# The first layer norm's gain and bias on the residual moved from GpSimd to VectorE, spread over the first half of the FFN loop

A Trainium2 kernel in raw Bass, reviewed for correctness before it was run.

## The reference

~~~python
import jax, jax.numpy as jnp
from jax import lax
import numpy as np
D_MODEL = 2048
BATCH = 1
SEQ = 256
DEPTH = 1
HEAD_DIM = 64
N_Q_HEADS = 32
N_KV_HEADS = 4
GROUP = N_Q_HEADS // N_KV_HEADS
WINDOW = 128
BLOCK = 128
D_ATTN = N_Q_HEADS * HEAD_DIM
D_KV = N_KV_HEADS * HEAD_DIM
D_RNN = 2560
N_RNN_BLOCKS = 16
RNN_BLOCK_W = D_RNN // N_RNN_BLOCKS
RNN_CONV_W = 4
LRU_C = 8.0
D_FF = 3 * D_MODEL
FFN_CONV_W = 3
LN_EPS = 1e-5
ALPHA = (2 * DEPTH) ** 0.25
BETA = (8 * DEPTH) ** -0.25
SPLIT_SIZES = (D_ATTN, D_KV, D_KV, D_RNN, D_RNN, 2 * D_MODEL)
SPLIT_POINTS = tuple(int(s) for s in np.cumsum(SPLIT_SIZES)[:-1])
D_IN = int(sum(SPLIT_SIZES))
V_START = D_ATTN + D_KV
kernel_name = "hybrid_swa_rglru_gated_merge_deepnorm"
def alibi_slopes(n_heads):
    h = np.arange(1, n_heads + 1, dtype=np.float32)
    return jnp.asarray(2.0 ** (-8.0 * h / n_heads), dtype=jnp.float32)
def layer_norm(x, g, b):
    x32 = x.astype(jnp.float32)
    mu = jnp.mean(x32, axis=-1, keepdims=True)
    var = jnp.mean(jnp.square(x32 - mu), axis=-1, keepdims=True)
    y = (x32 - mu) * lax.rsqrt(var + LN_EPS) * g.astype(jnp.float32) + b.astype(jnp.float32)
    return y.astype(x.dtype)
def causal_dwconv(x, w, b):
    width = w.shape[0]
    s = x.shape[1]
    xp = jnp.pad(x, ((0, 0), (width - 1, 0), (0, 0)))
    y = sum(xp[:, k:k + s] * w[k] for k in range(width))
    return y + b
def sliding_window_attention(q, k, v, sinks):
    bsz, s = q.shape[0], q.shape[1]
    nb = s // BLOCK
    qb = q.reshape(bsz, nb, BLOCK, N_KV_HEADS, GROUP, HEAD_DIM)
    def band(t):
        tb = t.reshape(bsz, nb, BLOCK, N_KV_HEADS, HEAD_DIM)
        prev = jnp.pad(tb, ((0, 0), (1, 0), (0, 0), (0, 0), (0, 0)))[:, :-1]
        return jnp.concatenate([prev, tb], axis=2)
    kb, vb = band(k), band(v)
    scores = jnp.einsum('bnqhgd,bnkhd->bhgnqk', qb, kb).astype(jnp.float32) * (HEAD_DIM ** -0.5)
    qi = jnp.arange(BLOCK)[:, None]
    kj = jnp.arange(2 * BLOCK)[None, :]
    dist = BLOCK + qi - kj
    blk = jnp.arange(nb)[:, None, None]
    key_pos = (blk - 1) * BLOCK + kj
    valid = (dist >= 0) & (dist < WINDOW) & (key_pos >= 0)
    slopes = alibi_slopes(N_Q_HEADS).reshape(N_KV_HEADS, GROUP, 1, 1, 1)
    scores = scores - slopes * dist.astype(jnp.float32)
    scores = jnp.where(valid, scores, -jnp.inf)
    sink = sinks.astype(jnp.float32).reshape(N_KV_HEADS, GROUP, 1, 1, 1)
    m = jnp.maximum(jnp.max(scores, axis=-1, keepdims=True), sink)
    p = jnp.exp(scores - m)
    denom = jnp.sum(p, axis=-1, keepdims=True) + jnp.exp(sink - m)
    p = (p / denom).astype(v.dtype)
    o = jnp.einsum('bhgnqk,bnkhd->bnqhgd', p, vb)
    return o.reshape(bsz, s, D_ATTN)
def rg_lru(x, w_a, b_a, w_i, b_i, lam):
    bsz, s, _ = x.shape
    xb = x.reshape(bsz, s, N_RNN_BLOCKS, RNN_BLOCK_W)
    r = jax.nn.sigmoid(jnp.einsum('bsnc,ncd->bsnd', xb, w_a).reshape(bsz, s, D_RNN) + b_a)
    i = jax.nn.sigmoid(jnp.einsum('bsnc,ncd->bsnd', xb, w_i).reshape(bsz, s, D_RNN) + b_i)
    log_a = -LRU_C * r.astype(jnp.float32) * jax.nn.softplus(-lam.astype(jnp.float32))
    a = jnp.exp(log_a)
    u = jnp.sqrt(-jnp.expm1(2.0 * log_a)) * (i * x).astype(jnp.float32)
    def combine(left, right):
        a_l, b_l = left
        a_r, b_r = right
        return a_l * a_r, a_r * b_l + b_r
    _, h = lax.associative_scan(combine, (a, u), axis=1)
    return h.astype(x.dtype)
def setup_inputs(seed: int = 0) -> dict:
    key = jax.random.key(seed)
    ks = jax.random.split(key, 24)
    f32 = jnp.float32
    L = DEPTH
    nrm = lambda k, shape, scale: jax.random.normal(k, shape, f32) * scale
    x = jax.random.normal(ks[0], (BATCH, SEQ, D_MODEL), f32)
    w_in = nrm(ks[1], (L, D_MODEL, D_IN), D_MODEL ** -0.5)
    w_in = w_in.at[:, :, V_START:V_START + D_KV].multiply(BETA)
    b_gate = nrm(ks[2], (L, 2 * D_MODEL), 0.1)
    rnn_conv_w = nrm(ks[3], (L, RNN_CONV_W, D_RNN), RNN_CONV_W ** -0.5)
    rnn_conv_b = nrm(ks[4], (L, D_RNN), 0.02)
    lru_wa = nrm(ks[5], (L, N_RNN_BLOCKS, RNN_BLOCK_W, RNN_BLOCK_W), RNN_BLOCK_W ** -0.5)
    lru_ba = nrm(ks[6], (L, D_RNN), 0.02)
    lru_wi = nrm(ks[7], (L, N_RNN_BLOCKS, RNN_BLOCK_W, RNN_BLOCK_W), RNN_BLOCK_W ** -0.5)
    lru_bi = nrm(ks[8], (L, D_RNN), 0.02)
    a_c = jax.random.uniform(ks[9], (L, D_RNN), f32, minval=0.9, maxval=0.999)
    a0 = a_c ** (1.0 / LRU_C)
    lru_lambda = jnp.log(a0) - jnp.log1p(-a0)
    attn_sinks = nrm(ks[10], (L, N_Q_HEADS), 0.5)
    w_attn_proj = nrm(ks[11], (L, D_ATTN, D_MODEL), BETA * D_ATTN ** -0.5)
    w_rnn_proj = nrm(ks[12], (L, D_RNN, D_MODEL), BETA * D_RNN ** -0.5)
    w_out = nrm(ks[13], (L, D_MODEL, D_MODEL), BETA * D_MODEL ** -0.5)
    ln1_g = 1.0 + nrm(ks[14], (L, D_MODEL), 0.02)
    ln1_b = nrm(ks[15], (L, D_MODEL), 0.02)
    ffn_w_up = nrm(ks[16], (L, D_MODEL, D_FF), D_MODEL ** -0.5)
    ffn_w_gate = nrm(ks[17], (L, D_MODEL, D_FF), D_MODEL ** -0.5)
    ffn_conv_w = nrm(ks[18], (L, FFN_CONV_W, D_FF), FFN_CONV_W ** -0.5)
    ffn_conv_b = nrm(ks[19], (L, D_FF), 0.02)
    ffn_w_down = nrm(ks[20], (L, D_FF, D_MODEL), BETA * D_FF ** -0.5)
    ln2_g = 1.0 + nrm(ks[21], (L, D_MODEL), 0.02)
    ln2_b = nrm(ks[22], (L, D_MODEL), 0.02)
    return {"x": x, "w_in": w_in, "b_gate": b_gate, "rnn_conv_w": rnn_conv_w,
            "rnn_conv_b": rnn_conv_b, "lru_wa": lru_wa, "lru_ba": lru_ba, "lru_wi": lru_wi,
            "lru_bi": lru_bi, "lru_lambda": lru_lambda, "attn_sinks": attn_sinks,
            "w_attn_proj": w_attn_proj, "w_rnn_proj": w_rnn_proj, "w_out": w_out,
            "ln1_g": ln1_g, "ln1_b": ln1_b, "ffn_w_up": ffn_w_up, "ffn_w_gate": ffn_w_gate,
            "ffn_conv_w": ffn_conv_w, "ffn_conv_b": ffn_conv_b, "ffn_w_down": ffn_w_down,
            "ln2_g": ln2_g, "ln2_b": ln2_b}
def reference(x, w_in, b_gate, rnn_conv_w, rnn_conv_b, lru_wa, lru_ba, lru_wi, lru_bi,
              lru_lambda, attn_sinks, w_attn_proj, w_rnn_proj, w_out, ln1_g, ln1_b,
              ffn_w_up, ffn_w_gate, ffn_conv_w, ffn_conv_b, ffn_w_down, ln2_g, ln2_b):
    bsz, s, _ = x.shape
    for l in range(DEPTH):
        proj = x @ w_in[l]
        q, k, v, rx, ry, gl = jnp.split(proj, SPLIT_POINTS, axis=-1)
        q = q.reshape(bsz, s, N_Q_HEADS, HEAD_DIM)
        k = k.reshape(bsz, s, N_KV_HEADS, HEAD_DIM)
        v = v.reshape(bsz, s, N_KV_HEADS, HEAD_DIM)
        y_attn = sliding_window_attention(q, k, v, attn_sinks[l]) @ w_attn_proj[l]
        rx = causal_dwconv(rx, rnn_conv_w[l], rnn_conv_b[l])
        hr = rg_lru(rx, lru_wa[l], lru_ba[l], lru_wi[l], lru_bi[l], lru_lambda[l])
        y_rnn = (hr * jax.nn.gelu(ry, approximate=True)) @ w_rnn_proj[l]
        g_attn, g_rnn = jnp.split(jax.nn.sigmoid(gl + b_gate[l]), 2, axis=-1)
        mix = (g_attn * y_attn + g_rnn * y_rnn) @ w_out[l]
        x = layer_norm(ALPHA * x + mix, ln1_g[l], ln1_b[l])
        up = x @ ffn_w_up[l]
        gate = causal_dwconv(x @ ffn_w_gate[l], ffn_conv_w[l], ffn_conv_b[l])
        f = (jax.nn.gelu(gate, approximate=True) * up) @ ffn_w_down[l]
        x = layer_norm(ALPHA * x + f, ln2_g[l], ln2_b[l])
    return x
_drawn_inputs = setup_inputs
def setup_inputs(seed=0):
    import zlib
    import numpy as np
    out = dict(_drawn_inputs(seed))
    spreads = {}
    factors = {'b_gate': 51.72,
     'rnn_conv_b': 53.4,
     'lru_wa': 29.688,
     'lru_ba': 64.0,
     'lru_bi': 64.0,
     'lru_lambda': 27.528,
     'attn_sinks': 28.187,
     'ffn_conv_b': 8.0,
     'ln2_g': 7.645,
     'ln2_b': 7.817,
     'rnn_conv_w': 8.0,
     'lru_wi': 8.0,
     'w_rnn_proj': 8.0}
    for name, (base, spread) in spreads.items():
        noise = np.random.default_rng([zlib.crc32(name.encode()), seed]).standard_normal(out[name].shape)
        drawn = base * np.exp(spread * noise) if base else spread * noise
        out[name] = __import__('jax').numpy.asarray(drawn.astype(out[name].dtype))
    for name, factor in factors.items():
        out[name] = (out[name] * factor).astype(out[name].dtype)
    return out
~~~

## The kernel before

This version passed the check below.

Parts that the change does not touch are left out, as marked.

~~~python
from contextlib import ExitStack
import concourse.bass as bass
from concourse import mybir
F32 = mybir.dt.float32
F32R = mybir.dt.float32r
ACT = mybir.ActivationFunctionType
ALU = mybir.AluOpType
AX = mybir.AxisListType
P = 128
T = 256
TOK = T // P
D = 2048
KT = D // P
HD = 64
NH, NKV = 32, 4
D_KV = NKV * HD
D_RNN = 2560
RT = D_RNN // P
RB = 160
GRP = 5
D_FF = 3 * D
FT_HALF = D_FF // P // 2
LN_EPS = 1e-5
ALPHA = 2.0 ** 0.25
LRU_C = 8.0
SCALE = HD ** -0.5
COL_Q, COL_KV, COL_RX = 0, D, D + 2 * D_KV
COL_RY = COL_RX + D_RNN
COL_GA = COL_RY + D_RNN
COL_GR = COL_GA + D
PANELS = {}
# ... lines 32 to 36 left out
UNITS = {}
# ... lines 38 to 42 left out
LAST_UNIT = _u
WIDE = 1280
SLIM = 1024
LRU_LO = [0, 0, 1, 2, 3]
LRU_HI = [1, 2, 3, 4, 4]
LRU_AT = [0, 2, 5, 8, 11]
LRU_TILES = 13
LRU_PIECES = []
# ... lines 51 to 55 left out
PAR_BG, PAR_CW, PAR_CB, PAR_BA, PAR_BI, PAR_LAM = 0, 32, 112, 132, 152, 172
PAR_G1, PAR_B1, PAR_FW, PAR_FB = 192, 208, 224, 368
PAR_COLS = 416
CONST_ID, CONST_SLOPE, CONST_COLS = 0, P, P + NH
def layer_kernel(nc, consts, x, w_in, b_gate, rnn_conv_w, rnn_conv_b, lru_wa, lru_ba, lru_wi, lru_bi,
# ... lines 61 to 63 left out
    with ExitStack() as ctx:
        BASE = (nc.sbuf_base + 63) // 64 * 64
        def at(name, offset, shape, dt=F32):
            return nc.alloc_sbuf_tensor_at(name, shape, dt, offset=BASE + offset)
        def sem(name):
            return ctx.enter_context(nc.semaphore(name))
# ... lines 70 to 79 left out
        SMALL = 81920 + 32768
# ... lines 81 to 90 left out
        BIG = SMALL + 3648
# ... lines 92 to 118 left out
        bank = [ctx.enter_context(nc.psum_tensor(f"bank{b}", [P, 512], F32)) for b in range(8)]
        ACC = [[bank[0], bank[1], bank[2]], [bank[3], bank[4], bank[5]]]
# ... lines 121 to 151 left out
        out_stored, act_waited = sem("out_stored"), sem("act_waited")
        def load_chunk(sp, w_rows, chunk, kc, width, col, rot, slot, first=False):
            if not first:
                sp.wait_ge(lo_made, rot * 8 + 2 * slot - 6)
# ... lines 156 to 158 left out
        def load_panels(sp, w_rows, n, rot, count, kc, width, col):
            for pp in range(count):
                for c in range(4):
                    load_chunk(sp, w_rows, c, kc, width, (n + pp) * width + col, rot + pp, c)
        def split_hi(act, unit, j, size, refill=True):
            slot, chunk = j % 4, j // 2 % 4
            if j % 2 == 0:
                act.wait_ge(raw_loaded[chunk], (unit + j // 8 * 8) * 2 + 16)
            if refill:
                act.wait_ge(unit_used, unit + j - 3)
            half = j % 2 * size
            nc.scalar.activation(w_hi[:, slot, 0:size], raw[:, chunk, half:half + size], ACT.Copy)\
                .then_inc(hi_made, 1)
        def split_lo(dve, unit, j, size):
            slot, chunk, half = j % 4, j // 2 % 4, j % 2 * size
            dve.wait_ge(hi_made, unit + j + 1)
            nc.vector.tensor_tensor(w_lo[:, slot, 0:size], raw[:, chunk, half:half + size],
                                    w_hi[:, slot, 0:size].bitcast(F32), ALU.subtract).then_inc(lo_made, 1)
        PASSES = ((w_hi, 0), (w_hi, 1), (w_lo, 0))
        def panel_features(pe, unit, j0, acc, moving, kc, width, between=lambda j: None, columns=None):
            size = kc * width // 2
            tiles = width // P if columns is None else columns // P
            for j in range(8):
# ... lines 182 to 195 left out
                if columns is not None:
                    for t in range(TOK):
                        for k in range(kc):
# ... lines 199 to 202 left out
                            for n, (w, part) in enumerate(((w_hi, 0), (w_lo, 0), (w_hi, 1))):
                                last = nc.tensor.matmul(acc[1][:, t * T:t * T + T], moving[:, kt, part, t * P:t * P + P],
                                                        w[:, slot, at_ % size:at_ % size + width - columns],
                                                        start=(kt == 0 and n == 0 and t == 0),
                                                        stop=(j == 7 and n == 2 and kt == 4 * kc - 1), skip_group_check=True)
                last.then_inc(unit_used, 1)
                between(j)
        def panel_tokens(pe, unit, j0, acc, stationary, chunks, before=lambda j: None, tile0_first=False):
            def products(j, t):
                slot = (j0 + j) % 4
# ... lines 213 to 221 left out
            for j in range(together):
                before(j)
                pe.wait_ge(lo_made, unit + j0 + j + 1)
                products(j, 0)
                products(j, 1).then_inc(unit_used, 1)
            for j in range(together, 2 * chunks):
                before(j)
# ... lines 229 to 232 left out
            for j in range(together, 2 * chunks):
                products(j, 1).then_inc(unit_used, 1)
        def acc_of(name, pp):
            return ACC[(PANELS[name] + pp) % 2]
        block = ctx.enter_context(nc.Block())
        @block.sync
        def _(sp):
            sp.dma_start(const[:, :], consts[:, 0:CONST_COLS]).then_inc(const_loaded, 16)
            for n in range(4):
                cols, t = n // 2 * (D // 2), n % 2
                sp.dma_start(x_tok[:, t, cols:cols + D // 2], x[0, t * P:t * P + P, cols:cols + D // 2]).then_inc(x_loaded[n], 16)
            for c in range(4):
                load_chunk(sp, w_in[0], c, 4, 640, COL_RX, 0, c, first=True)
# ... lines 246 to 252 left out
            for n, row, src in rows:
                sp.dma_start(par_rows[row:row + src.shape[0], n, :], src).then_inc(par_loaded, 16)
            sp.dma_start(sinks[:, :], attn_sinks[0].partition_broadcast(P)).then_inc(par_loaded, 16)
            def load_lru(g):
# ... lines 257 to 259 left out
                        col = LRU_AT[t] * P + RB * b - LRU_LO[t] * P
                        sp.dma_start(lru_w[row:row + n, m, col:col + RB], w[0, ds(g * 4 + b, 1), r0:r0 + n, :]
                                     .rearrange("a r c -> (a r) c")).then_inc(lru_w_loaded, 16)
            sp.wait_ge(lru_zeroed, 1)
            load_lru(0)
            load_panels(sp, w_in[0], 0, 1, 1, 4, 640, COL_RY)
            with sp.Fori(1, 4) as n:
                load_panels(sp, w_in[0], n, n * 2, 1, 4, 640, COL_RX)
                sp.wait_ge(lru_zeroed, n + 1)
                load_lru(n)
                load_panels(sp, w_in[0], n, n * 2 + 1, 1, 4, 640, COL_RY)
            with sp.Fori(0, 5) as n:
                load_panels(sp, w_in[0], n, n + PANELS["q"], 1, 4, 512, COL_Q)
            with sp.Fori(0, 4) as n:
                load_panels(sp, w_rnn_proj[0], n, n + PANELS["rnn"], 1, 5, 512, 0)
            load_panels(sp, w_in[0], 0, PANELS["gr"], 1, 4, 512, COL_GR)
            sp.dma_start(dist, consts[:, CONST_COLS:CONST_COLS + 3 * P]).then_inc(dist_loaded, 16)
            with sp.Fori(1, 4) as n:
                load_panels(sp, w_in[0], n, n + PANELS["gr"], 1, 4, 512, COL_GR)
            with sp.Fori(0, 4) as n:
                load_panels(sp, w_in[0], n, n + PANELS["ga"], 1, 4, 512, COL_GA)
            with sp.Fori(0, 4) as n:
                load_panels(sp, w_attn_proj[0], n, n + PANELS["attn"], 1, 4, 512, 0)
            load_panels(sp, w_out[0], 0, PANELS["out"], 1, 4, 512, 0)
            for c in range(2):
                load_chunk(sp, w_out[0], c, 4, 512, 512, PANELS["out"] + 1, c)
            sp.wait_ge(mix_sum, 4)
            for t in range(TOK):
                sp.dma_start(res[:, t, :], x[0, t * P:t * P + P, :]).then_inc(res_loaded, 16)
            for c in range(2, 4):
                load_chunk(sp, w_out[0], c, 4, 512, 512, PANELS["out"] + 1, c)
            for n, v in enumerate((ln1_g, ln1_b)):
                sp.dma_start(ln_gb[:, n, :], v[0].partition_broadcast(P)).then_inc(ln_loaded, 16)
            with sp.Fori(2, 4) as n:
                load_panels(sp, w_out[0], n, n + PANELS["out"], 1, 4, 512, 0)
            rot = UNITS["ff0"] // 8
            for half in range(2):
                with sp.Fori(0, 6) as n:
                    col = n * 512 + half * 6 * 512
                    load_panels(sp, ffn_w_gate[0], 0, n * 2 + rot, 1, 4, 512, col)
                    load_panels(sp, ffn_w_up[0], 0, n * 2 + rot + 1, 1, 4, 512, col)
                if half == 0:
                    sp.wait_ge(res_made, 2 * TOK)
                    for n, v in enumerate((ln2_g, ln2_b)):
                        sp.dma_start(ln_gb[:, n, :], v[0].partition_broadcast(P)).then_inc(ln_loaded, 16)
                rot += 12
                w_down = ffn_w_down[0][half * D_FF // 2:(half + 1) * D_FF // 2, :]
                with sp.Fori(0, 2) as n:
                    for c in range(12):
                        load_chunk(sp, w_down, c % 6, 4, 512, n * 1024 + c // 6 * 512, n * 3 + rot + c // 4, c % 4)
                rot += 6
            for t, c0, c1, maker, count in OUT_PIECES:
                sp.wait_ge(ln2_done[maker], count)
                sp.dma_start(out[0, t * P:t * P + P, c0:c1], res[:, t, c0:c1]).then_inc(out_stored, 16)
            sp.wait_ge(out_stored, 16 * len(OUT_PIECES))
        @block.gpsimd
        def _(pool):
            nc.gpsimd.memset(lru_w[:, :, :], 0.0).then_inc(lru_zeroed, 1)
            for n in range(1, 4):
                pool.wait_ge(gates_done, n * GRP)
                nc.gpsimd.memset(lru_w[:, :, :], 0.0).then_inc(lru_zeroed, 1)
            pool.wait_ge(acc_free, PANELS["kv"] + 3)
            pool.wait_ge(unit_used, UNITS["gr"] - 2)
            for g in range(NKV):
                if g:
                    pool.wait_ge(scores_done, 8 * g)
                nc.gpsimd.tensor_copy(q_now[:, 0:2, :], q_all[:, 4 * g:4 * g + 2, :]).then_inc(staged_qk, 1)
                nc.gpsimd.tensor_copy(k_now, k_dup[:, g, :]).then_inc(staged_qk, 1)
                if g == 0:
                    pool.wait_ge(unit_used, UNITS["gr"])
                nc.gpsimd.tensor_copy(q_now[:, 2:4, :], q_all[:, 4 * g + 2:4 * g + 4, :]).then_inc(staged_qk, 1)
                if g:
                    pool.wait_ge(pv_done, 8 * g)
                nc.gpsimd.tensor_copy(v_now, v_all[:, :, HD * g:HD * g + HD]).then_inc(staged_v, 1)
            pool.wait_ge(ln_loaded, 32)
            pool.wait_ge(ln_turned, 8)
            for t in range(TOK):
                nc.gpsimd.tensor_tensor(res[:, t, :], res[:, t, :], ln_gb[:, 0, :], ALU.mult).then_inc(res_made, 1)
                pool.wait_ge(res_made, 2 * t + 1)
                nc.gpsimd.tensor_tensor(res[:, t, :], res[:, t, :], ln_gb[:, 1, :], ALU.add).then_inc(res_made, 1)
            pool.wait_ge(ln_loaded, 64)
            for n, (t, c) in enumerate(POOL_PIECES):
                cols = slice(c * D // 4, (c + 1) * D // 4)
                part = res[:, t, cols]
                pool.wait_ge(ln2_norm, n + 1)
                nc.gpsimd.tensor_tensor(part, part, ln_gb[:, 0, cols], ALU.mult).then_inc(ln2_mul, 1)
                pool.wait_ge(ln2_mul, n + 1)
                nc.gpsimd.tensor_tensor(part, part, ln_gb[:, 1, cols], ALU.add).then_inc(ln2_done[1], 1)
        @block.tensor
        def _(pe):
            pe.wait_ge(const_loaded, 16)
            for kt in range(KT):
                for t in range(TOK):
                    if kt % 8 == 0:
                        pe.wait_ge(x_loaded[kt // 8 * 2 + t], 16)
                    turned = nc.tensor.transpose(bank[kt // 2][:, kt % 2 * T + t * P:kt % 2 * T + t * P + P],
                                                 x_tok[:, t, kt * P:kt * P + P], ident)
                if kt % 2:
                    turned.then_inc(x_turned, 1)
            def turn_parameters():
                pe.wait_ge(par_loaded, 16 * 12)
                pe.wait_ge(x_lo_made, 8)
                col = 0
                for n, rows_ in enumerate((112, 112, 96, 96)):
                    turned = nc.tensor.transpose(bank[7][:, col:col + rows_], par_rows[0:rows_, n, :], ident[0:rows_, 0:rows_])
                    col += rows_
                turned.then_inc(par_turned, 1)
            def recurrence(i, during_x=lambda j: None):
                pe.wait_ge(gates_read, i * GRP + 1)
                pe.wait_ge(acc_free, i * 2 + 1)
                panel_features(pe, i * 16, 0, ACC[0], act_t, 4, 640, between=during_x)
                def gates(c):
                    feeds = [t for t in range(GRP) if LRU_LO[t] <= c <= LRU_HI[t]]
                    for m in range(2):
                        for t in feeds:
                            tile = (LRU_AT[t] + c - LRU_LO[t]) * P
                            for n, (w, v) in enumerate(((lru_w_hi, xc_hi), (lru_w_hi, xc_lo), (lru_w_lo, xc_hi))):
                                done = nc.tensor.matmul(gate_bank[c][:, m * T:m * T + T], w[:, m, tile:tile + P], v[:, t, :],
                                                        start=(t == feeds[0] and n == 0), stop=(t == feeds[-1] and n == 2))
                    done.then_inc(gates_done, 1)
                def between(j):
                    if j == 4:
# ... lines 382 to 409 left out
            def attention(i, first_head, pp):
# ... lines 411 to 425 left out
                def values(hh):
# ... lines 427 to 433 left out
                    nc.tensor.matmul(o_bank[pair][half:half + HD, P:T], v_now[:, 1, :], probs_t[hh % 2][:, T:3 * P],
                                     start=False, stop=True, skip_group_check=True).then_inc(pv_done, 1)
                def between(j):
                    if j == 0:
# ... lines 438 to 463 left out
            with pe.Fori(0, 2) as i:
                for pp in range(2):
                    pe.wait_ge(acc_free, i * 2 + (PANELS["attn"] + pp + 1))
                    panel_features(pe, i * 16 + UNITS["attn"], 8 * pp, acc_of("attn", pp), o_t, 4, 512,
                                   between=lambda j: pe.wait_ge(o_lo, NH // 2 + 2) if j == 6 and pp == 0 else None)
            pe.wait_ge(mix_lo, 3)
            for pp in range(4):
                pe.wait_ge(acc_free, PANELS["out"] + pp + 1)
                panel_tokens(pe, UNITS["out"], 8 * pp, acc_of("out", pp), act_t, 4,
                             before=lambda j: pe.wait_ge(mix_lo, 4) if j == 6 and pp == 0 else None, tile0_first=pp == 3)
            for t in range(TOK):
                for kt in range(KT):
# ... lines 476 to 481 left out
                    if t and kt % 2:
                        turned.then_inc(ln_turned, 1)
            def as_split(j):
                if j < 7:
# ... lines 486 to 488 left out
            for half in range(2):
                with pe.Fori(0, 6) as i:
                    for pp in range(2):
                        pe.wait_ge(acc_free, i * 2 + (PANELS[f"ff{half}"] + pp + 1))
                        panel_features(pe, i * 16 + UNITS[f"ff{half}"], 8 * pp, acc_of(f"ff{half}", pp), act_t, 4, 512,
                                       between=as_split if half == 0 and pp == 0 else lambda j: None)
                pe.wait_ge(ff_lo, 6 * half + 5)
                def last_four(j, pp):
                    if j == 10 and pp == 0:
                        pe.wait_ge(ff_lo, 6 * half + 6)
                if half == 0:
                    with pe.Fori(0, 2) as i:
# ... lines 501 to 510 left out
        def _(act):
# ... lines 512 to 520 left out
            for j in range(4):
                split_hi(act, 0, j, WIDE, refill=False)
            def refill(i, stride, base, js, size):
                for j in js:
                    split_hi(act, i * stride + base, j + 4, size)
# ... lines 526 to 530 left out
            def recurrence(i, last_size):
                def group(part):
                    return g_work[:, ds(i * GRP, GRP), part, :]
                def gates(c):
# ... lines 535 to 566 left out
                refill(i, 16, 0, range(16, 18), last_size)
                wait_apart(unit_used, i * 16 + 16)
                for c in range(GRP):
                    done = nc.scalar.activation(g_work[:, ds(i * GRP + c, 1), 1, :].rearrange("p a t -> p (a t)"),
                                                ACC[1][c // 2][:, c % 2 * T:c % 2 * T + T], ACT.Gelu_apprx_tanh)
                done.then_inc(acc_free, 1)
                refill(i, 16, 0, range(18, 19), last_size)
                wait_apart(g_prod, i + 1)
# ... lines 575 to 578 left out
            def copy_panel(i, name, pp, dst):
                wait_apart(unit_used, i * 16 + (UNITS[name] + 8 * pp + 8))
                for b in range(2):
                    done = nc.scalar.activation(dst[:, ds(i * 8 + (4 * pp + 2 * b), 2), :],
                                                acc_of(name, pp)[b][:, :].rearrange("p (k t) -> p k t", k=2), ACT.Copy)
                done.then_inc(acc_free, 1)
            with act.Fori(0, 2) as i:
                for pp in range(2):
# ... lines 587 to 590 left out
            refill(0, 0, UNITS["kv"], range(4, 8), WIDE)
            act.wait_ge(unit_used, UNITS["kv"] + 8)
            acc = acc_of("kv", 0)
            for parity in range(2):
# ... lines 595 to 656 left out
            for m in range(KT // 2):
                act.wait_ge(ln_turned, m + 1)
                for k in range(2):
                    kt = 2 * m + k
                    done = nc.scalar.activation(ln_t[:, kt, :], bank[LN_BANK[m]][:, k * T:k * T + T], ACT.Identity,
                                                scale=par[:, PAR_G1 + kt:PAR_G1 + kt + 1], bias=par[:, PAR_B1 + kt:PAR_B1 + kt + 1])
                done.then_inc(ln_made, 1)
                act.wait_ge(ln_made, m + 1)
                nc.scalar.activation(act_t[:, 2 * m:2 * m + 2, 0, :], ln_t[:, 2 * m:2 * m + 2, :], ACT.Copy).then_inc(ln_hi, 1)
                refill(0, 0, UNITS["out"], LN_REFILLS[m], SLIM)
            for half in range(2):
                with act.Fori(0, 6) as i:
                    base = UNITS[f"ff{half}"]
                    refill(i, 16, base, range(2, 12), SLIM)
                    act.wait_ge(acc_free, i * 2 + (PANELS[f"ff{half}"] + 3))
                    nc.scalar.activation(gate_c[:, :, :], gate_c[:, :, :], ACT.Gelu_apprx_tanh).then_inc(ff_gelu, 1)
                    refill(i, 16, base, range(12, 16), SLIM)
                    wait_apart(acc_free, i * 2 + (PANELS[f"ff{half}"] + 4))
                    nc.scalar.activation(f_t[:, ds(i * 4, 4), 0, :], f_raw[:, :, :], ACT.Copy).then_inc(ff_hi, 1)
                    refill(i, 16, base, range(16, 18), SLIM)
                if half == 0:
# ... lines 678 to 681 left out
            for t, pieces in enumerate((POOL_PIECES[:2], POOL_PIECES[2:])):
                deviation(t, 3 + t)
                act.wait_ge(ln_step, LN_STEPS * (3 + t))
                for _, c in pieces:
                    part = res[:, t, c * D // 4:(c + 1) * D // 4]
                    nc.scalar.activation(part, part, ACT.Identity, scale=lnv[:, t, 3:4], bias=lnv[:, t, 4:5]).then_inc(ln2_norm, 1)
        @block.vector
        def _(dve):
            dve.sem_inc(acc_free, 2)
            dve.sem_inc(o_lo, 2)
            for kt in range(0, KT, 2):
                dve.wait_ge(x_hi_made, kt // 2 + 1)
                nc.vector.tensor_tensor(act_t[:, kt:kt + 2, 1, :], bank[kt // 2][:, :].rearrange("p (k t) -> p k t", k=2),
                                        act_t[:, kt:kt + 2, 0, :].bitcast(F32), ALU.subtract).then_inc(x_lo_made, 1)
            for j in range(4):
                split_lo(dve, 0, j, WIDE)
            def refill(i, stride, base, js, size):
                for j in js:
                    split_lo(dve, i * stride + base, j + 4, size)
# ... lines 701 to 725 left out
            step(nc.vector.tensor_scalar(coef[:, 8, :], poly, -LRU_C, None, ALU.mult))
            def column(i, stride, col):
                return par[:, ds(i * stride + col, 1)]
            def recurrence(i, last_size):
                def group(part):
                    return g_work[:, ds(i * GRP, GRP), part, :]
                refill(i, 16, 0, range(3, 5), WIDE)
# ... lines 733 to 737 left out
                refill(i, 16, 0, range(7, 8), WIDE)
                dve.wait_ge(unit_used, i * 16 + 8)
                for k in range(4):
                    if k:
                        dve.wait_ge(conv_step, i * 19 + 5 * k)
                    for c in range(GRP):
# ... lines 744 to 747 left out
                        else:
                            done = nc.vector.scalar_tensor_tensor(xc[:, c, k:T], src, tap, xc[:, c, k:T], ALU.mult, ALU.add)
                        done.then_inc(acc_free if k == 3 and c == GRP - 1 else conv_step, 1)
                    if k % 2:
                        refill(i, 16, 0, range(8 + k // 2, 9 + k // 2), WIDE)
# ... lines 753 to 762 left out
                dve.wait_ge(lru_step, i * 3 + 2)
                nc.vector.scalar_tensor_tensor(group(0), group(0), 1.0, lru_r[:, :, :], ALU.add, ALU.mult).then_inc(v_made, 1)
                refill(i, 16, 0, range(15, 16), last_size)
                dve.wait_ge(root_made, i + 1)
# ... lines 767 to 778 left out
                nc.vector.tensor_tensor(g_t[:, ds(i * GRP, GRP), 1, :], xc[:, :, :],
                                        g_t[:, ds(i * GRP, GRP), 0, :].bitcast(F32), ALU.subtract).then_inc(g_lo, 1)
            with dve.Fori(0, 3) as i:
                recurrence(i, WIDE)
# ... lines 783 to 793 left out
            SOFT = 7
            for name, first_head in (("gr", 0), ("ga", 16)):
                with dve.Fori(0, 2) as i:
                    for pp in range(2):
# ... lines 798 to 803 left out
                        for hh in range(4):
                            dve.wait_ge(scores_done, i * 8 + (first_head + 4 * pp + hh + 1))
                            nc.vector.scalar_tensor_tensor(
                                s_buf[:, hh, :], dist, const[:, ds(i * 8 + (CONST_SLOPE + first_head + 4 * pp + hh), 1)],
                                s_bank[hh][:, 0:3 * P], ALU.mult, ALU.add).then_inc(scores_taken, 1)
                        dve.wait_ge(scores_taken, i * 8 + (first_head + 4 * pp + 4))
                        nc.vector.tensor_reduce(smax[:, :, :], s_buf[:, :, :].rearrange("p h (s k) -> p h s k", s=3), AX.X, ALU.max)\
# ... lines 811 to 821 left out
                        for blk in range(2):
                            nc.vector.tensor_tensor(by_block(sink_part, blk), by_block(bias, blk), sink, ALU.add)\
                                .then_inc(bias_made if blk else soft_step, 1)
                        refill(i, 16, base, range(8 * pp + 1, 8 * pp + 2), SLIM)
                        dve.wait_ge(exp_made, i * 2 + (first_head // 4 + pp + 1))
                        nc.vector.tensor_tensor(denom, sums, sink_part, ALU.add).then_inc(soft_step, 1)
                        soft(7)
                        nc.vector.reciprocal(denom, denom).then_inc(merged, 1)
# ... lines 830 to 834 left out
                        def take_o(pair):
                            dve.wait_ge(o_hi, i * 4 + (first_head // 2 + 2 * pp + pair + 1))
                            tile = i * 4 + (first_head // 2 + 2 * pp + pair)
                            nc.vector.tensor_tensor(o_t[:, ds(tile, 1), 1, :].rearrange("p a t -> p (a t)"),
                                                    o_bank[pair][:, 0:T],
                                                    o_t[:, ds(tile, 1), 0, :].rearrange("p a t -> p (a t)").bitcast(F32),
                                                    ALU.subtract).then_inc(o_lo, 1)
                        refill(i, 16, base, range(8 * pp + 2, 8 * pp + 7), SLIM)
                        take_o(0)
# ... lines 844 to 849 left out
            with dve.Fori(0, 2) as i:
                for pp in range(2):
                    refill(i, 16, UNITS["attn"], range(8 * pp, 8 * pp + 8), SLIM)
                    dve.wait_ge(unit_used, i * 16 + (UNITS["attn"] + 8 * pp + 8))
                    for b in range(2):
                        nc.vector.tensor_tensor(mix_raw[:, 2 * b:2 * b + 2, :],
                                                acc_of("attn", pp)[b][:, :].rearrange("p (k t) -> p k t", k=2),
                                                g_attn[:, ds(i * 8 + (4 * pp + 2 * b), 2), :], ALU.mult)\
                            .then_inc(acc_free if b else attn_gated, 1)
                    dve.wait_ge(attn_gated, i * 2 + (pp + 1))
                    dve.wait_ge(acc_free, i * 2 + (PANELS["attn"] + pp + 3))
# ... lines 861 to 863 left out
                    nc.vector.tensor_tensor(act_t[:, ds(i * 8 + 4 * pp, 4), 1, :], mix_raw[:, :, :],
                                            act_t[:, ds(i * 8 + 4 * pp, 4), 0, :].bitcast(F32), ALU.subtract).then_inc(mix_lo, 1)
            def add_residual(i, name, pp, n_units, scale):
                dve.wait_ge(unit_used, i * (2 * n_units) + (UNITS[name] + n_units * (pp + 1)))
                for t in range(TOK):
                    part = res[:, t, ds(i * 1024 + 512 * pp, 512)]
                    nc.vector.scalar_tensor_tensor(part, part, scale, acc_of(name, pp)[t][:, :], ALU.mult, ALU.add)\
                        .then_inc(acc_free if t else res_step, 1)
            def panel_stats(i, name, pp, step0):
                dve.wait_ge(res_step, i * 2 + (step0 + pp + 1))
                dve.wait_ge(acc_free, i * 2 + (PANELS[name] + pp + 3))
                for t in range(TOK):
                    nc.vector.bn_stats(stats[:, t, ds(i * 2 + pp, 1), :].rearrange("p a s -> p (a s)"),
                                       res[:, t, ds(i * 1024 + 512 * pp, 512)]).then_inc(stat_step, 1)
            def last_sums(name, t, scale, count):
                if t == 0:
                    dve.wait_ge(tile0_summed, (count + 1) // 2)
                else:
                    dve.wait_ge(unit_used, UNITS["ff0"] if name == "out" else LAST_UNIT)
                part = res[:, t, 3 * D // 4:]
                nc.vector.scalar_tensor_tensor(part, part, scale, acc_of(name, 3)[t][:, :], ALU.mult, ALU.add)\
                    .then_inc(acc_free if t else res_step, 1)
                if t == 0:
                    dve.wait_ge(res_step, 4 if name == "out" else 12)
                else:
                    dve.wait_ge(acc_free, PANELS[name] + 6)
                nc.vector.bn_stats(stats[:, t, 3, :], part).then_inc(stat_step, 1)
                dve.wait_ge(stat_step, 7 + t if name == "out" else 15 + t)
                before = LN_STEPS * (count - 1)
                nc.vector.bn_aggr(lnv[:, t, 0:2], stats[:, t, :, :].rearrange("p a s -> p (a s)")).then_inc(ln_step, 1)
                dve.wait_ge(ln_step, before + 1)
                nc.vector.tensor_scalar(lnv[:, t, 1:2], lnv[:, t, 1:2], LN_EPS, None, ALU.add).then_inc(ln_step, 1)
                dve.wait_ge(ln_root, count)
                nc.vector.reciprocal(lnv[:, t, 3:4], lnv[:, t, 2:3]).then_inc(ln_step, 1)
                dve.wait_ge(ln_step, before + 3)
                nc.vector.scalar_tensor_tensor(lnv[:, t, 4:5], lnv[:, t, 0:1], -1.0, lnv[:, t, 3:4], ALU.mult, ALU.mult)\
                    .then_inc(ln_step, 1)
            for pp in range(3):
                refill(0, 0, UNITS["out"], range(8 * pp, 8 * pp + 8), SLIM)
                dve.wait_ge(res_loaded, 32)
                add_residual(0, "out", pp, 8, ALPHA)
                panel_stats(0, "out", pp, 0)
            refill(0, 0, UNITS["out"], range(24, 28), SLIM)
            for t in range(TOK):
                last_sums("out", t, ALPHA, t + 1)
                for c in range(4):
                    part = res[:, t, c * D // 4:(c + 1) * D // 4]
                    nc.vector.tensor_scalar(part, part, lnv[:, t, 0:1], lnv[:, t, 3:4], ALU.subtract, ALU.mult).then_inc(ln_norm, 1)
                if t == 0:
                    refill(0, 0, UNITS["out"], range(28, 29), SLIM)
            for m in range(KT // 2):
                dve.wait_ge(ln_hi, m + 1)
                nc.vector.tensor_tensor(act_t[:, 2 * m:2 * m + 2, 1, :], ln_t[:, 2 * m:2 * m + 2, :],
                                        act_t[:, 2 * m:2 * m + 2, 0, :].bitcast(F32), ALU.subtract).then_inc(ln_lo, 1)
                refill(0, 0, UNITS["out"], LN_REFILLS[m], SLIM)
            for half in range(2):
                name = f"ff{half}"
                with dve.Fori(0, 6) as i:
                    base = UNITS[name]
                    refill(i, 16, base, range(2, 8), SLIM)
                    dve.wait_ge(unit_used, i * 16 + (base + 8))
                    for k in range(3):
                        if k:
                            dve.wait_ge(ff_conv, i * 11 + (66 * half + 4 * k))
                        for c in range(4):
                            src = acc_of(name, 0)[c // 2][:, c % 2 * T:c % 2 * T + T - k]
                            tap = column(i, 4, PAR_FW + 2 * FT_HALF * (2 - k) + FT_HALF * half + c)
                            if k == 0:
                                done = nc.vector.tensor_scalar(gate_c[:, c, :], src, tap,
                                                               column(i, 4, PAR_FB + FT_HALF * half + c), ALU.mult, ALU.add)
                            else:
                                done = nc.vector.scalar_tensor_tensor(gate_c[:, c, k:T], src, tap, gate_c[:, c, k:T], ALU.mult, ALU.add)
                            done.then_inc(acc_free if k == 2 and c == 3 else ff_conv, 1)
                    refill(i, 16, base, range(8, 16), SLIM)
                    dve.wait_ge(unit_used, i * 16 + (base + 16))
                    dve.wait_ge(ff_gelu, i + (6 * half + 1))
                    for b in range(2):
                        nc.vector.tensor_tensor(f_raw[:, 2 * b:2 * b + 2, :], acc_of(name, 1)[b][:, :].rearrange("p (k t) -> p k t", k=2),
                                                gate_c[:, 2 * b:2 * b + 2, :], ALU.mult).then_inc(acc_free if b else ff_prod, 1)
                    dve.wait_ge(ff_hi, i + (6 * half + 1))
                    nc.vector.tensor_tensor(f_t[:, ds(i * 4, 4), 1, :], f_raw[:, :, :],
                                            f_t[:, ds(i * 4, 4), 0, :].bitcast(F32), ALU.subtract).then_inc(ff_lo, 1)
                    refill(i, 16, base, range(16, 18), SLIM)
                name = f"down{half}"
                if half == 0:
                    dve.wait_ge(res_made, 2 * TOK)
                    with dve.Fori(0, 2) as i:
                        for pp in range(2):
                            refill(i, 24, UNITS[name], range(12 if pp else 2, 12 * pp + 12), SLIM)
                            add_residual(i, name, pp, 12, ALPHA)
                        refill(i, 24, UNITS[name], range(24, 26), SLIM)
                else:
                    for pp in range(3):
                        refill(0, 0, UNITS[name], range(12 * pp if pp else 2, 12 * pp + 12), SLIM)
                        add_residual(0, name, pp, 12, 1.0)
                        panel_stats(0, name, pp, 8)
                    refill(0, 0, UNITS[name], range(36, 44), SLIM)
            dve.wait_ge(ln_loaded, 64)
            n = 0
            for t, pieces in enumerate((DVE_PIECES[:2], DVE_PIECES[2:])):
                last_sums("down1", t, 1.0, 3 + t)
                for _, c in pieces:
                    cols = slice(c * D // 4, (c + 1) * D // 4)
                    part = res[:, t, cols]
                    nc.vector.scalar_tensor_tensor(part, part, lnv[:, t, 0:1], ln_gb[:, 0, cols], ALU.subtract, ALU.mult)\
                        .then_inc(ln2_step, 1)
                    n += 1
                    dve.wait_ge(ln2_step, n)
                    nc.vector.scalar_tensor_tensor(part, part, lnv[:, t, 3:4], ln_gb[:, 1, cols], ALU.mult, ALU.add)\
                        .then_inc(ln2_done[0], 1)
LN_STEPS = 4
LN_VAR = 2
LN_BANK = [3, 4, 0, 2, 5, 6, 7, 1]
LN_REFILLS = [(29,), (30,), (31,), (32,), (33,), (), (), ()]
DVE_PIECES = [(0, 0), (0, 1), (1, 1), (1, 2), (1, 3)]
POOL_PIECES = [(0, 2), (0, 3), (1, 0)]
OUT_PIECES = [(0, 0, D // 2, 0, 2), (0, D // 2, D, 1, 2), (1, D // 4, 3 * D // 4, 0, 4), (1, 0, D // 4, 1, 3),
              (1, 3 * D // 4, D, 0, 5)]
MERGED = {"gr": (0, 4), "ga": (8, 2)}
_INS = ["x", "w_in", "b_gate", "rnn_conv_w", "rnn_conv_b", "lru_wa", "lru_ba", "lru_wi", "lru_bi",
        "lru_lambda", "attn_sinks", "w_attn_proj", "w_rnn_proj", "w_out", "ln1_g", "ln1_b", "ffn_w_up",
        "ffn_w_gate", "ffn_conv_w", "ffn_conv_b", "ffn_w_down", "ln2_g", "ln2_b"]
def shape_constants():
    import numpy as np
    q = np.arange(P)[:, None]
    k = np.arange(2 * P)[None, :]
    d = P + q - k
    neg = np.where((d >= 0) & (d < P), -d, -1e30).astype(np.float32)
# ... lines 992 to 994 left out
def kernel(**inputs):
# ... lines 996 to 1003 left out
    args = [nc.dram_tensor(n, a.shape, _mybir.dt.from_np(a.dtype), kind="ExternalInput").ap() for n, a in arrays.items()]
    args.append(nc.dram_tensor("out_0_dram", (1, T, D), _mybir.dt.float32, kind="ExternalOutput").ap())
# ... lines 1006 to 1009 left out
~~~

## The change

The residual that enters the second layer norm needs the first layer norm's gain and bias, which GpSimd applied in four whole-row instructions. The change gives this work to VectorE, in four column blocks of 512 that cover both token tiles through a broadcast of the `ln_gb` rows. One block is done in each of the first four trips of the `ff0` loop, between two groups of weight splits. The loop body becomes a function `gated`, the six trips become a loop of four and a loop of two, and the waits on `res_made` are raised to the new total of eight.

~~~diff
--- before.py
+++ after.py
@@ -298,9 +298,9 @@
                     col = n * 512 + half * 6 * 512
                     load_panels(sp, ffn_w_gate[0], 0, n * 2 + rot, 1, 4, 512, col)
                     load_panels(sp, ffn_w_up[0], 0, n * 2 + rot + 1, 1, 4, 512, col)
                 if half == 0:
-                    sp.wait_ge(res_made, 2 * TOK)
+                    sp.wait_ge(res_made, 8)
                     for n, v in enumerate((ln2_g, ln2_b)):
                         sp.dma_start(ln_gb[:, n, :], v[0].partition_broadcast(P)).then_inc(ln_loaded, 16)
                 rot += 12
                 w_down = ffn_w_down[0][half * D_FF // 2:(half + 1) * D_FF // 2, :]
@@ -330,14 +330,8 @@
                 nc.gpsimd.tensor_copy(q_now[:, 2:4, :], q_all[:, 4 * g + 2:4 * g + 4, :]).then_inc(staged_qk, 1)
                 if g:
                     pool.wait_ge(pv_done, 8 * g)
                 nc.gpsimd.tensor_copy(v_now, v_all[:, :, HD * g:HD * g + HD]).then_inc(staged_v, 1)
-            pool.wait_ge(ln_loaded, 32)
-            pool.wait_ge(ln_turned, 8)
-            for t in range(TOK):
-                nc.gpsimd.tensor_tensor(res[:, t, :], res[:, t, :], ln_gb[:, 0, :], ALU.mult).then_inc(res_made, 1)
-                pool.wait_ge(res_made, 2 * t + 1)
-                nc.gpsimd.tensor_tensor(res[:, t, :], res[:, t, :], ln_gb[:, 1, :], ALU.add).then_inc(res_made, 1)
             pool.wait_ge(ln_loaded, 64)
             for n, (t, c) in enumerate(POOL_PIECES):
                 cols = slice(c * D // 4, (c + 1) * D // 4)
                 part = res[:, t, cols]
@@ -915,39 +909,58 @@
                 dve.wait_ge(ln_hi, m + 1)
                 nc.vector.tensor_tensor(act_t[:, 2 * m:2 * m + 2, 1, :], ln_t[:, 2 * m:2 * m + 2, :],
                                         act_t[:, 2 * m:2 * m + 2, 0, :].bitcast(F32), ALU.subtract).then_inc(ln_lo, 1)
                 refill(0, 0, UNITS["out"], LN_REFILLS[m], SLIM)
+            def residual_affine(i):
+                cols = ds(i * 512, 512)
+                part = res[:, :, cols]
+                dve.wait_ge(ln_loaded, 32)
+                dve.wait_ge(ln_turned, 8)
+                nc.vector.tensor_tensor(part, part, ln_gb[:, 0:1, cols].broadcast_to([P, TOK, 512]), ALU.mult).then_inc(res_made, 1)
+                dve.wait_ge(res_made, i * 2 + 1)
+                nc.vector.tensor_tensor(part, part, ln_gb[:, 1:2, cols].broadcast_to([P, TOK, 512]), ALU.add).then_inc(res_made, 1)
+            def gated(half, i, affine):
+                name = f"ff{half}"
+                base = UNITS[name]
+                refill(i, 16, base, range(2, 8), SLIM)
+                dve.wait_ge(unit_used, i * 16 + (base + 8))
+                for k in range(3):
+                    if k:
+                        dve.wait_ge(ff_conv, i * 11 + (66 * half + 4 * k))
+                    for c in range(4):
+                        src = acc_of(name, 0)[c // 2][:, c % 2 * T:c % 2 * T + T - k]
+                        tap = column(i, 4, PAR_FW + 2 * FT_HALF * (2 - k) + FT_HALF * half + c)
+                        if k == 0:
+                            done = nc.vector.tensor_scalar(gate_c[:, c, :], src, tap,
+                                                           column(i, 4, PAR_FB + FT_HALF * half + c), ALU.mult, ALU.add)
+                        else:
+                            done = nc.vector.scalar_tensor_tensor(gate_c[:, c, k:T], src, tap, gate_c[:, c, k:T], ALU.mult, ALU.add)
+                        done.then_inc(acc_free if k == 2 and c == 3 else ff_conv, 1)
+                refill(i, 16, base, range(8, 12), SLIM)
+                if affine:
+                    residual_affine(i)
+                refill(i, 16, base, range(12, 16), SLIM)
+                dve.wait_ge(unit_used, i * 16 + (base + 16))
+                dve.wait_ge(ff_gelu, i + (6 * half + 1))
+                for b in range(2):
+                    nc.vector.tensor_tensor(f_raw[:, 2 * b:2 * b + 2, :], acc_of(name, 1)[b][:, :].rearrange("p (k t) -> p k t", k=2),
+                                            gate_c[:, 2 * b:2 * b + 2, :], ALU.mult).then_inc(acc_free if b else ff_prod, 1)
+                dve.wait_ge(ff_hi, i + (6 * half + 1))
+                nc.vector.tensor_tensor(f_t[:, ds(i * 4, 4), 1, :], f_raw[:, :, :],
+                                        f_t[:, ds(i * 4, 4), 0, :].bitcast(F32), ALU.subtract).then_inc(ff_lo, 1)
+                refill(i, 16, base, range(16, 18), SLIM)
             for half in range(2):
-                name = f"ff{half}"
-                with dve.Fori(0, 6) as i:
-                    base = UNITS[name]
-                    refill(i, 16, base, range(2, 8), SLIM)
-                    dve.wait_ge(unit_used, i * 16 + (base + 8))
-                    for k in range(3):
-                        if k:
-                            dve.wait_ge(ff_conv, i * 11 + (66 * half + 4 * k))
-                        for c in range(4):
-                            src = acc_of(name, 0)[c // 2][:, c % 2 * T:c % 2 * T + T - k]
-                            tap = column(i, 4, PAR_FW + 2 * FT_HALF * (2 - k) + FT_HALF * half + c)
-                            if k == 0:
-                                done = nc.vector.tensor_scalar(gate_c[:, c, :], src, tap,
-                                                               column(i, 4, PAR_FB + FT_HALF * half + c), ALU.mult, ALU.add)
-                            else:
-                                done = nc.vector.scalar_tensor_tensor(gate_c[:, c, k:T], src, tap, gate_c[:, c, k:T], ALU.mult, ALU.add)
-                            done.then_inc(acc_free if k == 2 and c == 3 else ff_conv, 1)
-                    refill(i, 16, base, range(8, 16), SLIM)
-                    dve.wait_ge(unit_used, i * 16 + (base + 16))
-                    dve.wait_ge(ff_gelu, i + (6 * half + 1))
-                    for b in range(2):
-                        nc.vector.tensor_tensor(f_raw[:, 2 * b:2 * b + 2, :], acc_of(name, 1)[b][:, :].rearrange("p (k t) -> p k t", k=2),
-                                                gate_c[:, 2 * b:2 * b + 2, :], ALU.mult).then_inc(acc_free if b else ff_prod, 1)
-                    dve.wait_ge(ff_hi, i + (6 * half + 1))
-                    nc.vector.tensor_tensor(f_t[:, ds(i * 4, 4), 1, :], f_raw[:, :, :],
-                                            f_t[:, ds(i * 4, 4), 0, :].bitcast(F32), ALU.subtract).then_inc(ff_lo, 1)
-                    refill(i, 16, base, range(16, 18), SLIM)
+                if half == 0:
+                    with dve.Fori(0, 4) as i:
+                        gated(0, i, True)
+                    with dve.Fori(4, 6) as i:
+                        gated(0, i, False)
+                else:
+                    with dve.Fori(0, 6) as i:
+                        gated(1, i, False)
                 name = f"down{half}"
                 if half == 0:
-                    dve.wait_ge(res_made, 2 * TOK)
+                    dve.wait_ge(res_made, 8)
                     with dve.Fori(0, 2) as i:
                         for pp in range(2):
                             refill(i, 24, UNITS[name], range(12 if pp else 2, 12 * pp + 12), SLIM)
                             add_residual(i, name, pp, 12, ALPHA)
~~~

## The check

The check is the build for the chip, then a run in the instruction-level simulator with its race detector on. The run must end, and the outputs must be finite and agree with the reference within bounds. The ways it can end:

A. it passes
B. a data race: two accesses to the same memory (SBUF, PSUM or DRAM) that nothing orders, a PSUM bank conflict among them
C. a semaphore race: a wait that different increments can meet, or an increment or clear that is not ordered with a wait and can change what the wait sees
D. deadlock or hang: instructions wait on each other for ever, whether the build finds the cycle, the simulator stops, or the run times out
E. NaN or inf turns up in an output or on the way
F. wrong values: finite, but they differ from the reference by more than the check allows
G. a read of memory that was never written or still holds another tile's data, or an access out of bounds
H. the build refuses the kernel: no space, an operand or instruction that the hardware rules do not allow, or a check of the builder such as low-precision accumulation
I. the chip stops the program with an error

## The review, before the run

**`res`, earlier accesses.** VectorE normalises `res` in place with increments of `ln_norm`, and TensorE then transposes it. `residual_affine` overwrites it after `dve.wait_ge(ln_turned, 8)`. Only the `t == 1`, odd `kt` transposes increment `ln_turned`, which gives exactly 8. TensorE finishes in program order, so 8 covers every transposing read of both tiles. The removed GpSimd code relied on the same wait. The wait also orders the new VectorE read behind VectorE's own normalising writes, by way of TensorE.

**`res` inside the block.** The multiply writes `part`, and the add waits for `res_made >= i * 2 + 1`. Trip `i` starts with at most `2i` earlier increments, so the wait needs this trip's multiply. VectorE is the only incrementer and completes in order. Consecutive trips touch disjoint columns, so no wait is needed between one add and the next multiply.

**`res`, later accesses.** The four trips give 4 × 2 = 8. VectorE's `dve.wait_ge(res_made, 8)` precedes the first `add_residual` of `down0`. ScalarE and GpSimd touch `res` again only after `ln_step` and `ln2_norm`, which follow that wait. Dropping the GpSimd writes therefore leaves no unordered access.

**`ln_gb` reused for `ln2`.** SP overwrites the buffer only after `sp.wait_ge(res_made, 8)`, when the last add has finished reading it. The old total of 4 would have let the DMA in after trip 1, but both waits were raised. `dve.wait_ge(ln_loaded, 32)` needs both `ln1` DMAs in full. The `ln2` DMAs cannot add to that count before all four trips have passed the wait. GpSimd's `ln_loaded >= 64` needs all four DMAs.

**`ln_gb` lives longer.** It now holds `ln1` until trip 3 of `ff0`. The allocation lines are not shown. However, the earlier version could already load `ln2` there while `ff0` was still using `gate_c`, `f_raw`, `f_t`, `act_t` and the weight slots. Those buffers therefore should not share its bytes.

**Deadlock.** SP issues the `ln1` loads before any `ff0` panel. VectorE has already waited for all eight `ln_hi`, which depend on `ln_turned`, so the two new waits block nothing new. SP reaches its `res_made` wait after issuing `ff0` trip 5, whose chunks are paced by `lo_made` only a few units back. VectorE has passed trip 3 by then, and its affine work needs nothing that SP issues later.

**Loop split.** `Fori(0, 4)` and `Fori(4, 6)` keep the absolute `i`. The targets `i * 16 + (base + 8)`, `i * 11 + (66 * half + 4 * k)` and `i + (6 * half + 1)` are unchanged. Each trip still adds 11 to `ff_conv`, one convolution increment and one product increment to `acc_free`, and one to `ff_lo`. The refills `range(2, 8)`, `range(8, 12)`, `range(12, 16)` and `range(16, 18)` cover the same units in the same order. Nonzero loop starts are already used, as in `sp.Fori(1, 4)`.

**Shapes and bounds.** `res[:, :, ds(i * 512, 512)]` is `[128, 2, 512]`, and the largest column is 3 × 512 + 512 = 2048. `ln_gb[:, 0:1, cols]` is `[128, 1, 512]`, repeated over tokens with step zero. All operands are fp32 in SBUF from partition 0, so VectorE's two-input quadrant rule is met. In-place elementwise access uses the same pattern on both sides.

**Numerics.** The operation is still multiply then add in fp32, with `ALPHA` applied later. Each of the 2 × 2048 columns is handled once.

**Least trusted place.** It is `broadcast_to` on a slice with a run-time offset: no visible line uses that method, so its legality rests on the builder. A second, smaller doubt is a left-out line that still depends on the old `res_made` total. The visible consumers are SP and VectorE, and both are updated.

Chances: A 89%, B 3%, C 1%, D 1%, E 0.5%, F 1.5%, G 0.5%, H 3%, I 0.5%.

Forecast: A

## The result

The version passed the check. It also gave the right result on a Trainium2 chip.

## Which parts matter

Each of these was run through the same check:

- the change without its part at lines 302 to 302 (from `sp.wait_ge(res_made, 2 * TOK)`) of the kernel before: passed the check
- the change without its part at lines 334 to 339 (from `pool.wait_ge(ln_loaded, 32)`) of the kernel before: failed with a data race ("RaceCondition: Single-core race (core 0) / READ(res_85) without proper synchronization with prior op WRITE(res_85) which is Pool instruction #27, but this READ is only synchronized with Pool instructions through #24. / Prior Instruction I-956 :  PL TensorTensor wait:S[res_made]>=1 out=[dt.float32@res_85_set:[[4096, 128], [1, 2048]]] in=[dt.float32@res_85_set:[[4096, 128], [1, 2048]], dt.float32@ln_gb_86_set+2048:[[4096, 128], [1, 2048]]] op=AluOpType.add  update:S[res_made]++1")
- the change without its part at lines 919 to 949 (from `for half in range(2):`) of the kernel before: deadlocked ("DeadlockException: Deadlock detected! / simulate(): machine quiescent with 30 timeline(s) still parked — deadlock: /   core 0 I-11147: parked on SemWait { wait: SyncWait { sync_type: semaphore, id: 120, ant_name: Some("hi_made"), wait_mode: sem_ge_reg, wait_value: None, wait_reg: Some("DVE_tmp_11144") }, receive_overhead_ns: 7 }")

## Why

**Who writes `res`.** In this phase the change leaves VectorE as the only engine that applies the gain and bias to `res`. The run that kept the GpSimd lines shows why. The detector stopped at a read of `res_85` not synchronised with "Pool instruction #27", an add with `wait:S[res_made]>=1` that writes 2048 columns from the start of `res`, which is tile 0. The message does not name the reader's engine. The new VectorE code waits for `ln_loaded`, `ln_turned` and `res_made`, and none of these proves that GpSimd's add has finished.

**Transposes before the overwrite.** `dve.wait_ge(ln_turned, 8)` covers TensorE's reads of both tiles. It is also covered a second way. VectorE has already waited for eight `ln_hi`, and ScalarE makes the last of them after `act.wait_ge(ln_turned, m + 1)` with `m = 7`. Dropping the new wait alone should therefore do no harm (not run).

**Multiply before add.** Trip `i` begins with at most `2i` increments of `res_made`, so `dve.wait_ge(res_made, i * 2 + 1)` can be met only by that trip's multiply. A constant target of 1 would already be met from trip 1 on. The add would then read what the multiply had just written with no wait between them (not run).

**Reuse of `ln_gb`.** The final total is 4 × 2 = 8, and SP now waits for 8. The run that left SP's wait at `2 * TOK` passed, so this line does not carry the order alone. The loads before it do. The last `ff0` chunk has `rot = UNITS["ff0"] // 8 + 11` and slot 3. With `base = UNITS["ff0"]` a multiple of 8, its wait is `lo_made >= base + 88`.

VectorE makes that increment for unit `base + 87`, in trip 5 at `j = 3` of `refill(i, 16, base, range(2, 8), SLIM)`. The last affine block is in trip 3, after unit `base + 63`. SP thus cannot reach the `ln2` loads until VectorE has passed the last add. The raised wait states the need directly and could matter if the affine moved past that split in trip 5.

**No hang on `res_made`.** SP's wait stands in code order before the `down0` loads. VectorE needs the first `down0` unit, `base + 96`, at `j = 12` of trip 5. The eighth increment comes in trip 3, before that, so it needs no `down0` load.

The run without the VectorE part shows the opposite. No engine raises `res_made`, so SP stops and the `down0` chunks are never loaded. ScalarE then has no raw data for unit `base + 96`, and VectorE waits for `hi_made >= base + 97`. The printed waiter is on `hi_made` with a register target, which fits that place. The other parked timelines are not printed.

**Loop split.** `Fori(0, 4)` and `Fori(4, 6)` keep the absolute `i`, so the targets on `unit_used`, `ff_conv`, `ff_gelu` and `ff_hi` are as before. Restarting the second loop at 0 would have repeated old unit numbers (not run).

**Operands.** The build accepted `ln_gb[:, 0:1, cols].broadcast_to([P, TOK, 512])` with a run-time column offset, and the values agreed with the reference.

**Not settled.** No run removes VectorE's raised wait before `down0` alone, and no timing is shown. The buffer addresses are left out. That `ln_gb` overlaps nothing live rests on the pass.

## On a chip

This version gave the right result on a Trainium2 chip, so the step-zero broadcast and the in-place arithmetic held there in that run as well as in the simulator. According to the Trainium skill's page "VectorE: DVE Perf Modes", a VectorE read directly after a VectorE write can be stale without a semaphore; the code's `dve.wait_ge(res_made, i * 2 + 1)` guards that pair. Nothing shown says whether the chip runs faster.

## The review in hindsight

The forecast was right. The deciding steps were the count of 4 × 2 = 8 on `res_made`, the check that `i * 2 + 1` needs the same trip's multiply, and the check that every later access to `res` follows VectorE's wait.

One step was wrong: "The old total of 4 would have let the DMA in after trip 1". The run with the old SP wait passed. The review's own deadlock paragraph held the answer, since it says SP reaches that wait after issuing trip 5 of `ff0` and that VectorE has passed trip 3 by then. Working out `lo_made >= base + 88` from `load_chunk` would have shown that the pacing already orders the DMA behind the last add.

The same pacing weakens the heading "`ln_gb` lives longer". Before the change SP also reached the `ln2` loads only after the `ff0` loads, so the `ln1` rows already stayed that long. Only their last read moved. Neither slip changed the outcome, and the doubt about `broadcast_to` was closed by the build.

## What to carry to other kernels

When work moves from one engine to another, check that the old engine's copy is gone: the run that kept both raced on `res`. Then recount the semaphore the work raises, and ask what else stops if its increments never come; in the run without the VectorE part the missing increments surfaced as a wait on `hi_made`. Before calling a wait essential, see whether an earlier wait on the same engine already implies it, as the pacing on `lo_made` did here.
